# A change to a kernel

A Trainium2 kernel in raw Bass. Each change is traced through the code before it is run; then its result is given, and at the end why.

## The inputs

From the reference program:

~~~python
D_MODEL = 2048
BATCH = 1
SEQ = 512
DEPTH = 1
DEC_BATCH = 1
DEC_SEQ = 32
PAST_LEN = 256
CHUNK = 64
N_META = 16
MIX_WIDTH = D_MODEL
HEAD_DIM = 128
ATTN_WIDTH = MIX_WIDTH // 2
CONV_WIDTH = MIX_WIDTH - ATTN_WIDTH
N_HEADS = ATTN_WIDTH // HEAD_DIM
CONV_GROUP = 128
CONV_K = 3
D_FF = ((8 * D_MODEL // 3 + 255) // 256) * 256
IN_WIDTH = 3 * ATTN_WIDTH + 3 * CONV_WIDTH
SPLITS = [ATTN_WIDTH, 2 * ATTN_WIDTH, 3 * ATTN_WIDTH, 3 * ATTN_WIDTH + CONV_WIDTH, 3 * ATTN_WIDTH + 2 * CONV_WIDTH]
Q_BLOCK = 128
EPS = 1e-6
SB_SCALE = HEAD_DIM ** -0.5
kernel_name = "hymba_stickbreak_shortconv_stream_step"
_drawn_inputs = setup_inputs
def setup_inputs(seed: int = 0) -> dict:
    key = jax.random.key(seed)
    ks = jax.random.split(key, 20)
    f32 = jnp.float32
    def nrm(k, shape, scale):
        return jax.random.normal(k, shape, f32) * scale
    def gain(k, shape):
        return 1.0 + 0.05 * jax.random.normal(k, shape, f32)
    return {
        "x_prompt": nrm(ks[0], (BATCH, SEQ, D_MODEL), 1.0),
        "x_sample": nrm(ks[1], (DEC_BATCH, DEC_SEQ, D_MODEL), 1.0),
        "cache_k": nrm(ks[2], (DEPTH, DEC_BATCH, PAST_LEN, N_HEADS, HEAD_DIM), 1.0),
        "cache_v": nrm(ks[3], (DEPTH, DEC_BATCH, PAST_LEN, N_HEADS, HEAD_DIM), 1.0),
        "state_conv": nrm(ks[4], (DEPTH, DEC_BATCH, CONV_K - 1, CONV_WIDTH), 1.0),
        "meta": nrm(ks[5], (N_META, D_MODEL), 1.0),
        "w_in": nrm(ks[6], (DEPTH, D_MODEL, IN_WIDTH), D_MODEL ** -0.5),
        "w_out": nrm(ks[7], (DEPTH, MIX_WIDTH, D_MODEL), MIX_WIDTH ** -0.5),
        "conv_w": nrm(ks[8], (DEPTH, CONV_K, CONV_WIDTH), CONV_K ** -0.5),
        "g_pre_mix": gain(ks[9], (DEPTH, D_MODEL)),
        "g_post_mix": gain(ks[10], (DEPTH, D_MODEL)),
        "g_attn_out": gain(ks[11], (DEPTH, ATTN_WIDTH)),
        "g_conv_out": gain(ks[12], (DEPTH, CONV_WIDTH)),
        "g_pre_ffn": gain(ks[13], (DEPTH, D_MODEL)),
        "g_post_ffn": gain(ks[14], (DEPTH, D_MODEL)),
        "w_gate": nrm(ks[15], (DEPTH, D_MODEL, D_FF), D_MODEL ** -0.5),
        "w_up": nrm(ks[16], (DEPTH, D_MODEL, D_FF), D_MODEL ** -0.5),
        "w_down": nrm(ks[17], (DEPTH, D_FF, D_MODEL), D_FF ** -0.5),
    }
def setup_inputs(seed=0):
    import zlib
    import numpy as np
    out = dict(_drawn_inputs(seed))
    spreads = {}
    factors = {}
    for name, (base, spread) in spreads.items():
        noise = np.random.default_rng([zlib.crc32(name.encode()), seed]).standard_normal(out[name].shape)
        drawn = base * np.exp(spread * noise) if base else spread * noise
        out[name] = __import__('jax').numpy.asarray(drawn.astype(out[name].dtype))
    for name, factor in factors.items():
        out[name] = (out[name] * factor).astype(out[name].dtype)
    return out
~~~

## The kernel

This version passes the check below. Parts that the changes do not touch are left out, as marked.

~~~python
from contextlib import ExitStack
import concourse.bass as bass
from concourse import mybir
F32 = mybir.dt.float32
F32R = mybir.dt.float32r
ALU = mybir.AluOpType
ACT = mybir.ActivationFunctionType
P = 128
EPS = 1e-6
def build_layer(nc, x_prompt, x_sample, cache_k, cache_v, state_conv, meta, w_in, w_out, conv_w,
                g_pre_mix, g_post_mix, g_attn_out, g_conv_out, g_pre_ffn, g_post_ffn,
                w_gate, w_up, w_down,
# ... lines 13 to 17 left out
    TP = NMETA + SEQ
    TS = x_sample.shape[1]
    T = TP + TS
    HALF = T // 2
    LATE = slice(NMETA, T)
    LHALF = (T - NMETA) // 2
    KC = D // P
# ... lines 25 to 33 left out
    TK = 8
    LEAD = 3
    SLOTS = 4
# ... lines 37 to 42 left out
    KH = KC // 2
    TH = (T - NMETA) // 2
    TL = 2 * TH
    FF = DFF // P
    STEPS = FF
    RING_T = 4
    B11, B21, T2, T3, T1, T4, B22 = range(7)
    A11, A12, S2, S3, S1, A22, S4 = range(7)
# ... lines 51 to 72 left out
    with ExitStack() as ctx:
# ... lines 74 to 84 left out
        resid = misc[:, :].rearrange("p (c t) -> p c t", c=KC)
# ... lines 86 to 126 left out
        s2_raw = sb_at("s2_raw", 69632, [P, KH, TH])
        s1_raw = sb_at("s1_raw", 112640, [P, KH, TH])
# ... lines 129 to 132 left out
        m1, u2, m7 = ([sb_at(f"{name}_{odd}", (at, at_odd)[odd], [P, TH]) for odd in range(2)]
# ... lines 134 to 137 left out
        gate = sb_at("gate", 189440, [P, 4, TH])
# ... lines 139 to 169 left out
        ps = ctx.enter_context(nc.psum_tensor("ps", [P, 8, 512], F32))
# ... lines 171 to 255 left out
        x_normed = sem("x_normed")
        s_made = sem("s_made")
        xs_hi = sem("xs_hi")
        xs_lo = sem("xs_lo")
        panel_loaded = [sem(f"panel_loaded{j}") for j in range(3)]
        second_loaded = sem("second_loaded")
        t_made = sem("t_made")
        tile_hi = sem("tile_hi")
        tile_lo = sem("tile_lo")
        product_done = sem("product_done")
        m1_copied = sem("m1_copied")
        u2_copied = sem("u2_copied")
        m7_copied = sem("m7_copied")
        c11_made = sem("c11_made")
        c22_made = sem("c22_made")
        c21_made = sem("c21_made")
        silu_made = sem("silu_made")
# ... lines 273 to 339 left out
        def multiply(slot, nk, width, col, x_hi, x_lo, x_at, out, ks, first, last):
# ... lines 341 to 344 left out
            for k in ks:
                for w, x, begins, ends in ((hi, x_hi, first and k == 0, False), (hi, x_lo, False, False),
                                           (lo, x_hi, False, last and k == nk - 1)):
                    for h in range(2):
                        mm = nc.tensor.matmul(out[:, h, :], w[:, k, col:col + width],
                                              x[:, x_at + k, token + h * half:token + (h + 1) * half],
                                              start=begins, stop=ends)
            return mm
        w_in_v = w_in[0].rearrange("(k p) n -> p k n", p=P)
        w_out_v = w_out[0].rearrange("(k p) n -> p k n", p=P)
        gate_up = [w[0].rearrange("(k p) n -> p k n", p=P) for w in (w_gate, w_up)]
        w_down_v = w_down[0].rearrange("(j h p) n -> p h j n", h=2, p=P)
        LAST = STEPS - 1
        first_pair = [sum(KBS[:b]) for b in range(len(KBS) + 1)]
        PRE = 4
        def products_by(step, q):
# ... lines 361 to 370 stand in the diff
            if step == 0:
                return (panels[0], panel_loaded[0], 16) if half == 0 else (second_panel, second_loaded, 16)
            if step == 1:
                return panels[half], panel_loaded[half], (2 - half) * 16
            load = 2 * step + half
            slot = (load - 2) % 3
            return panels[slot], panel_loaded[slot], 16 * ((load - 2) // 3 + 1 + (slot == 0))
        def tile_shape(step):
            return (KH, P) if step < STEPS else (KBS[(step - STEPS) // NQ], 2 * P)
# ... lines 380 to 382 left out
        def panel_view(step, half):
            k, n = tile_shape(step)
            flat = panel_of(step, half)[0][:, :, :].rearrange("p k n -> p (k n)")
            return flat[:, 0:2 * k * n].rearrange("p (k n) -> p k n", n=2 * n)
        def block_of_weights(step, half, n):
            width = tile_shape(step)[1]
# ... lines 389 to 400 stand in the diff
            return ps[:, 4 * (step % 2) + "acb".index(letter), 0:TH]
        def quarter(buf, t, n):
            return buf[:, ((1, 2), (0, 3))[t][n], :]
        def down_banks(d, q):
            pair = {"a": 3 * (d % 2), "c": 1, "b": 2}["acababa"[q]]
            return ps[:, 2 * pair:2 * pair + 2, 0:TH]
# ... lines 407 to 409 left out
        def _(sp):
            xp = x_prompt[0]
            def load_x(h):
                f = slice(x_parts[h] * P, x_parts[h + 1] * P)
                sp.dma_start(x_tok[0][0:NMETA, f], meta[:, f]).then_inc(x_loaded[0][h], 16)
                sp.dma_start(x_tok[0][NMETA:P, f], xp[0:P - NMETA, f]).then_inc(x_loaded[0][h], 16)
                for j in range(1, QB):
                    sp.dma_start(x_tok[j][:, f], xp[j * P - NMETA:(j + 1) * P - NMETA, f])\
                      .then_inc(x_loaded[j][h], 16)
                sp.dma_start(x_tok[QB][0:TAIL, f], xp[SEQ - TAIL:SEQ, f]).then_inc(x_loaded[QB][h], 16)
                sp.dma_start(x_tok[QB][TAIL:TAIL + TS, f], x_sample[0][:, f]).then_inc(x_loaded[QB][h], 16)
            def load(phase, k, src):
                t = tile_no(phase, k)
                o = out_tile(phase, k)
                if o >= WIDER + 4:
                    sp.wait_ge(lo_ready, t - 3)
                elif o >= WIDER + 2:
                    sp.wait_ge(n1_ready, HEADS + GROUPS)
                elif not known(t) or t >= 2:
                    sp.wait_ge(lo_ready, t - 1)
                dst = raw_slot(phase, k).rearrange("p (k n) -> p k n", k=src.shape[-2])
                sp.dma_start(dst, src).then_inc(raw_loaded(phase, k)[0], 16)
# ... lines 432 to 451 left out
            for j in range(QB + 1):
                sp.wait_ge(x_loaded[j][2], 32 if j in (0, QB) else 16)
            for c in range(KC):
                if c in (8, 12):
                    load_first(c // 4)
                sp.wait_ge(h_left, c + 1)
                sp.wait_ge(h_right, c + 1)
                sp.dma_start(h_scr[:, c, :], h_ring[:, c % RING, :]).then_inc(h_stored[c % RING], 16)
# ... lines 460 to 472 left out
            sp.wait_ge(mixed, HEADS + GROUPS)
            sp.wait_ge(conv_stored, 32)
            sp.wait_ge(k_stored, 48 * HEADS)
            for j in range(2):
                sp.wait_ge(v_stored[j], 48 * HEADS // 2)
            for j in range(RING):
                sp.wait_ge(h_stored[j], 16 * (KC // RING))
            for q in range(2, KC):
                load_out(q)
                if q < 6:
                    c0 = 4 * (q - 2)
                    sp.dma_start(resid[:, c0:c0 + 4, :], h_scr[:, c0:c0 + 4, :]).then_inc(h_loaded, 16)
            for k in range(PRE):
                load((4, KC, T_OUT), k, gate_up[k // 2][:, TK * (k % 2):TK * (k % 2 + 1), 0:P])
            def load_panel(step, half):
                _, loaded, _ = panel_of(step, half)
                if step < STEPS:
                    src = gate_up[step % 2][:, KH * half:KH * (half + 1), step // 2 * 2 * P:(step // 2 + 1) * 2 * P]
                else:
                    b, m = (step - STEPS) // NQ, (step - STEPS) % NQ
                    src = w_down_v[:, half, first_pair[b]:first_pair[b + 1], 4 * P * m:4 * P * (m + 1)]
                sp.dma_start(panel_view(step, half), src).then_inc(loaded, 16)
            sp.wait_ge(lo_ready, T_FF)
            load_panel(0, 0)
            load_panel(0, 1)
            def store_hidden(j):
                sp.wait_ge(hid_split, j + 1)
                for part, src in enumerate((hid_hi, hid_lo)):
# ... lines 501 to 513 stand in the diff
                if step == LAST + 3:
                    store_hidden(FF // 2 - 1)
                if step > 3 and step % 2 == 0 and step // 2 - 2 < FF // 2 - 1:
                    store_hidden(step // 2 - 2)
                if step == ALL - NQ + 1:
                    sp.wait_ge(product_done, 7 * (ALL - NQ))
                    sp.dma_start(h2_back[:, :, :], h_scr[:, :, LATE]).then_inc(h2_back_loaded, 16)
            for u in range(UNITS):
                g, j = u // (QB + 1), u % (QB + 1)
                n, f = rows_of(j), slice(4 * P * g, 4 * P * (g + 1))
                sp.wait_ge(y_made, u + 1)
                out = y_prompt[0][j * P:(j + 1) * P, f] if j < QB else y_sample[0][:, f]
                sp.dma_start(out, y_tok[0:n, j, f]).then_inc(y_stored, 16)
            sp.wait_ge(y_stored, 16 * UNITS)
        @block.tensor
        def _(pe):
            acts = (act_hi, act_lo)
            halves_of_tile = (list(range(TK // 2)), list(range(TK // 2, TK)))
            def chunk(phase, k, no, points, late=False):
# ... lines 533 to 535 left out
                for half in range(2):
                    pe.wait_ge(lo_ready, tile_no(phase, k + half) + 1)
                    for part in range(2):
                        mm = multiply((k + half) % SLOTS, TK, P, 0, *acts, TK * half, out,
# ... lines 540 to 542 left out
                    mm.then_inc((first_used, chunk_done)[half], 1)
# ... lines 544 to 547 left out
            for c in range(KC + 3):
                if c < KC:
# ... lines 550 to 554 left out
                    for j in range(QB + 1):
# ... lines 556 to 558 left out
                        mm = turn(x_bank(c, j), x_tok[j][0:n, c * P:(c + 1) * P], n)
                    mm.then_inc(x_turned, 1)
# ... lines 561 to 563 left out
                if c >= 3:
# ... lines 565 to 568 left out
                    mm = multiply(k // TK, TK, P, 0, act_hi, act_lo, k // TK * TK, acc[0], [k % TK],
                                  k < TK, k >= TK)
                    if k % TK == TK - 1:
                        mm.then_inc((first_used, chunk_done)[k // TK], 1)
            pe.wait_ge(h_left, KC)
            pe.wait_ge(h_right, KC)
            def input_sums():
                pe.wait_ge(diag_ready, 1)
                for j in range(QB + 1):
                    n = P if j < QB else TAIL + TS
                    mm = nc.tensor.matmul((bank_a, bank_b)[j // 4][:, j % 4 * P:j % 4 * P + n], neg1[0:n, :],
                                          buf_e[0:n, j * P:j * P + n], start=j % 4 == 0, stop=True,
                                          skip_group_check=True)
                mm.then_inc(ms_ready, 1)
            def row_sums(added_up, made, total, square):
                pe.wait_ge(added_up, KC - 1)
                for part, x in enumerate((total, square)):
                    if part:
                        pe.wait_ge(made, KC)
                    for h, bank in enumerate((bank_a, bank_b)):
                        mm = nc.tensor.matmul(bank[:, 0:LHALF], neg1[:, :], x[:, h * LHALF:(h + 1) * LHALF],
                                              start=part == 0, stop=part == 1)
                mm.then_inc(ms_ready, 1)
# ... lines 592 to 660 left out
            def turn_cache(i, *bank_free):
                pe.wait_ge(kc_loaded, 16 * (i + 1))
                pe.wait_ge(*bank_free)
                for j in range(2):
                    mm = turn(bank_d[:, j * P:(j + 1) * P], kc_tok[:, j, :], P)
                mm.then_inc(kc_turned, 1)
            def turn_main(src, done, copied, bank_free):
                pe.wait_ge(*copied)
                pe.wait_ge(*bank_free)
                for j in range(QB):
                    mm = turn(bank_d[:, j * P:(j + 1) * P], src[:, j * P:(j + 1) * P], P)
                mm.then_inc(done, 1)
            def turn_ends(i):
                pe.wait_ge(k_copied, i + 1)
                for j, src in enumerate((vT, kT)):
                    turn(bank_d[0:TAIL, j * P:(j + 1) * P], src[:, MAIN:TP], P)
                    mm = turn(bank_d[0:TS, (2 + j) * P:(3 + j) * P], src[:, TP:T], P)
                mm.then_inc(ends_turned, 1)
# ... lines 679 to 744 left out
            def out_part(e, half, ks):
# ... lines 746 to 748 left out
                for k in ks:
                    c = TK * half + k
                    for w, part in ((hi, 0), (hi, 1), (lo, 0)):
                        x = mx_lo[t][:, (c + 1) % KC, :] if part else mx_hi[t][:, c, :]
                        mm = nc.tensor.matmul(ps[:, n % 4, 0:TH], w[:, k, :], x,
                                              start=c == 0 and w is hi and part == 0,
                                              stop=c == KC - 1 and w is lo, skip_group_check=True)
                if ks[-1] == TK - 1:
                    mm.then_inc((first_used, chunk_done)[half], 1)
            def out_sums(t):
                for part, (x, added_up) in enumerate(((buf_g[:, tokens_of(t)], (sq_added, (KC - 1) * (t + 1))),
# ... lines 760 to 762 left out
                    mm = nc.tensor.matmul(ps[:, 4 + 2 * t, 0:TH], neg1[:, :], x, start=part == 0, stop=part == 1)
                mm.then_inc(ms_ready, 1)
# ... lines 765 to 792 left out
            def pre_product(k):
                step, q = k // 2, k % 2
                pe.wait_ge(lo_ready, T_OUT + 4 * KC + k + 1)
                pe.wait_ge(xs_lo, 3 if q else 2)
                pe.wait_ge(out_copied, 2 * KC)
                hi, lo = (w[:, k, :].rearrange("p (k n) -> p k n", k=TK) for w in (w_hi, w_lo))
                for c in range(KH):
                    for w, part in ((hi, 0), (hi, 1), (lo, 0)):
                        mm = nc.tensor.matmul(step_bank(step, "ac"[q]), w[:, c, :], xs[q][:, part, c, :],
                                              start=c == 0 and w is hi and part == 0, stop=c == KH - 1 and w is lo,
                                              skip_group_check=True)
                mm.then_inc(product_done, 1)
            def h2_sums(g):
                pe.wait_ge(h2_squared, 4 + g + 1)
                for c in range(4 * g, 4 * g + 4):
                    mm = nc.tensor.matmul(ps[:, 7, 0:TH], neg1[:, :], h2_sq[1][:, c, :], start=c == 0, stop=c == KC - 1)
                if g == 3:
                    mm.then_inc(ms_ready, 1)
            def keep_busy(n, bank):
                for _ in range(n):
                    nc.tensor.matmul(ps[:, bank, 0:TH], neg1_r[:, :], xs[A11][:, 0, 0, :], start=True, stop=True,
                                     skip_group_check=True)
            def keep_busy_last(n):
                for _ in range(n):
                    nc.tensor.matmul(ps[:, 5, 0:2 * P], neg1_r[:, :], t_hi[:, 0, 0:2 * P], start=True, stop=True,
                                     skip_group_check=True)
            pe.wait_ge(ms_log, 3)
            for k in range(3):
                pre_product(k)
            for g in range(2):
                h2_sums(g)
            pre_product(3)
            for g in range(2, 4):
                h2_sums(g)
# ... lines 827 to 835 stand in the diff
                    for w, part in ((hi, 0), (hi, 1), (lo, 0)):
                        mm = nc.tensor.matmul(out, w[:, k, :], xs[x][:, part, k, :],
# ... lines 838 to 852 stand in the diff
                    if q == B21 and step >= 2:
                        pe.wait_ge(c11_made, step - 1)
                    if q == T2:
                        pe.wait_ge(m1_copied, step + 1)
                    if q == T3 and step >= 2:
                        pe.wait_ge(c21_made, step - 1)
                    if q == T1:
                        pe.wait_ge(u2_copied, step + 1)
                    if q == T4:
# ... lines 862 to 868 stand in the diff
                    i = ring(STEPS + d, q)
                    slot = XD_AT[(7 * b + q) % XD]
                    pe.wait_ge(tile_lo, i + 1)
                    if m == 0:
                        pe.wait_ge(xd_loaded[(7 * b + q) % XD], 32 * ((7 * b + q) // XD + 1))
                    if d == 0:
                        if q == B11:
                            pe.wait_ge(silu_made, 4 * (STEPS // 2))
                        if q == B21:
                            pe.wait_ge(c21_made, STEPS - 1)
                        if q == T3:
                            pe.wait_ge(c12_up, STEPS // 2)
                            pe.wait_ge(c11_made, STEPS)
                    if d == 1 and q == B11:
                        pe.wait_ge(c21_made, STEPS)
                    in_y = {B11: 7 * (d - 1), B21: 7 * (d - 1) + 2, T2: 7 * d + 1, T3: 7 * (d - 1) + 6,
                            T1: 7 * d + 3, T4: 7 * d + 4, B22: 7 * d + 5}[q]
# ... lines 886 to 889 left out
                    for n in range(2):
                        for k in range(KBS[b]):
                            for w, part in ((hi, 0), (hi, 1), (lo, 0)):
                                mm = nc.tensor.matmul(out[:, n, :], w[:, k, n * P:(n + 1) * P], xd[:, slot, part, k, :],
                                                      start=q in (B11, B21, T3) and k == 0 and w is hi and part == 0,
                                                      stop=k == KBS[b] - 1 and w is lo, skip_group_check=True)
                    mm.then_inc(product_done, 1)
            def token_sums(x, begins=False, ends=False):
                for j in range(QB + 1):
                    n = rows_of(j)
                    mm = nc.tensor.matmul(ps[0:n, 0, j:j + 1], x[:, j * P:j * P + n], neg1[:, 0:1],
                                          start=begins and j == 0, stop=ends, skip_group_check=True)
                return mm
            def turn_unit(u, is_y):
# ... lines 904 to 912 left out
                for c in range(4 * g, 4 * g + 4):
                    src = y_of(c) if is_y else h2_back[:, c, :]
                    mm = turn(turned_bank(u, is_y)[0:n, (c - 4 * g) * P:(c - 4 * g + 1) * P],
                              src[:, j * P:j * P + n], P)
                mm.then_inc((h_turned, y_turned)[is_y], 1)
# ... lines 918 to 923 left out
            token_sums(y_sq_sum, begins=True)
# ... lines 925 to 935 left out
        def _(act):
            A = nc.scalar.activation
# ... lines 938 to 953 left out
            def make_rstd(r):
                act.wait_ge(ms_ready, r + 1)
                if r:
                    out = rstd[:, tokens_of((r - 1) // 2)]
                    A(out, ps[:, 3 + r, 0:TH], ACT.Ln, scale=-1.0 / D, bias=eps[:, 0:1]).then_inc(ms_log, 1)
# ... lines 959 to 964 left out
                A(out, out, ACT.Exp, scale=-0.5).then_inc(rstd_ready, 1)
# ... lines 966 to 971 left out
            def norm_finish(n, bank=bank_d):
# ... lines 973 to 976 left out
                A(buf_e[:, LATE], buf_e[:, LATE], ACT.Exp, scale=-0.5).then_inc(norm_ready, 1)
# ... lines 978 to 985 left out
            def soft_finish(a):
                act.wait_ge(abs_ready, a + 1)
                A(soft, soft, ACT.Exp, scale=-1.0).then_inc(exp_ready, 1)
                act.wait_ge(exp_ready, a + 1)
                A(soft, soft, ACT.Ln, bias=1.0).then_inc(log_ready, 1)
            def softplus_high(a):
                act.wait_ge(sp_ready, a + 1)
                A(sp_hi, relu, ACT.Copy).then_inc(sp_hi_ready, 1)
# ... lines 994 to 998 left out
            def square_mix(src, n, ready):
                act.wait_ge(*ready)
                if not known(n) or n > 0:
                    act.wait_ge(mixed, n)
                A(buf_e[:, LATE], src[:, LATE], ACT.Square).then_inc(sq_ready, 1)
                act.wait_ge(sq_ready, n + 1)
                A(sq_hi, buf_e[:, NMETA:TP], ACT.Copy).then_inc(sq_hi_ready, 1)
            def square_row(src, out, made, added_up, c):
# ... lines 1007 to 1010 left out
                A(out, src, ACT.Square).then_inc(made, 1)
# ... lines 1012 to 1131 left out
            def mix_high(c):
                act.wait_ge(first_used, 3 * end)
                act.wait_ge(mixed, c + 1)
                nc.scalar.copy(mx_hi[0][:, c, :], wide_c[:, c, tokens_of(0)]).then_inc(mix_hi, 1)
            def mix_high_late(g):
                act.wait_ge(chunk_done, 3 * end)
                nc.scalar.copy(mx_hi[1][:, 4 * g:4 * g + 4, :], wide_c[:, 4 * g:4 * g + 4, tokens_of(1)])\
# ... lines 1139 to 1157 left out
            def x_block(c0, n, t):
                return resid[:, c0:c0 + n, tokens_of(t)]
            def x_high(x, src, *ready, k=0, n=KH):
                act.wait_ge(*ready)
                nc.scalar.copy(xs[x][:, 0, k:k + n, :], src).then_inc(xs_hi, 1)
            def square_stream(t, g):
                act.wait_ge(h2_made, 4 * t + g + 1)
                h = x_block(4 * g, 4, t)
                A(h2_sq[t][:, 4 * g:4 * g + 4, :], h, ACT.Square).then_inc(h2_squared, 1)
                act.dma_start(h_scr[:, 4 * g:4 * g + 4, tokens_of(t)], h).then_inc(h2_stored, 16)
            act.wait_ge(mixed, end)
            for e in range(2 * KC):
# ... lines 1170 to 1181 left out
                A(squares[n % 2][:, t * TH:(t + 1) * TH], ps[:, n % 4, 0:TH], ACT.Square).then_inc(sq_made, 1)
# ... lines 1183 to 1189 left out
                if e == KC + 11:
                    x_high(A11, x_block(0, KH // 2, 0), x_normed, 2, n=KH // 2)
                if e == KC + 12:
                    x_high(A11, x_block(KH // 2, KH // 2, 0), x_normed, 2, k=KH // 2, n=KH // 2)
                if e == KC + 13:
                    x_high(A12, x_block(KH, KH, 0), x_normed, 4)
            for ahead in range(4 * KC + LEAD - 2, OUT_T):
                round_weights((4, ahead // 4, T_OUT), ahead % 4)
# ... lines 1198 to 1204 stand in the diff
                    act.wait_ge(t_made, 4 * step + {T1: 1, T2: 2, T3: 3, T4: 4}[q])
                nc.scalar.copy(tile_of(t_hi, i), raw_tile(i)).then_inc(tile_hi, 1)
            make_rstd(3)
# ... lines 1208 to 1219 stand in the diff
            def finish_gate(step, j):
                silu(quarter(gate, 1, 0), (c21_made, step + 1))
                act.wait_ge(product_done, products_by(step, B22))
                A(quarter(gate, 0, 1), step_bank(step, "a"), ACT.Silu).then_inc(silu_made, 1)
            def copy_out(out, step, q, letter, made):
                act.wait_ge(product_done, products_by(step, q))
                if step >= 2:
                    if step % 2:
                        act.wait_ge(hid_made, step // 2)
                    else:
                        act.wait_ge({B11: c11_made, T2: c21_made, T3: c22_made}[q], step - 1)
                A(out[step % 2][:, :], step_bank(step, letter), ACT.Copy).then_inc(made, 1)
# ... lines 1232 to 1243 left out
            def load_hidden_after(step, q):
# ... lines 1245 to 1247 left out
                elif step == STEPS + 2 and 0 <= q < 5:
                    first = (7 + q,)
                for i in first:
                    act.wait_ge(product_done, 7 * LAST + i // 2 + 1)
                    load_hidden(i)
                d = step - STEPS
                if d >= 0 and d % NQ == NQ - 1 and 0 <= q < 7:
                    i = d // NQ * 7 + q + XD
# ... lines 1256 to 1274 stand in the diff
                if not is_gate and j:
                    round_hidden(j - 1)
# ... lines 1277 to 1292 stand in the diff
                tile_high(ring(step + 1, T2))
            def scale_chunk(c):
                A(y_of(c), y_of(c), ACT.Copy, scale=cols[:, C_POSTFFN + c:C_POSTFFN + c + 1]).then_inc(y_scaled, 1)
            def square_chunks(d, n):
                for c in (4 * (d % NQ) + 2 * n, 4 * (d % NQ) + 2 * n + 1):
                    act.wait_ge(y_added, 7 * d + 6 + n)
# ... lines 1299 to 1301 left out
            for d in range(DSTEPS):
                for q in range(3, 10):
                    if STEPS + d + q // 7 < ALL:
                        tile_high(ring(STEPS + d, q))
                    if d == 0 and q == 8:
                        round_hidden(FF // 2 - 1)
                    if q == 3:
                        load_hidden_after(STEPS + d - 1, 6)
                    else:
                        load_hidden_after(STEPS + d, q - 4)
                    if d > DSTEPS - NQ and q in (4, 6):
                        square_chunks(d - 1, q // 2 - 2)
            last = y_parts[1][:, LASTC - KH:, :]
# ... lines 1315 to 1317 left out
            A(y_sq_last[:, 2:4, tokens[1]], last[:, 2:4, tokens[1]], ACT.Square).then_inc(last_squared, 1)
# ... lines 1319 to 1324 left out
            A(y_sq_last[:, 2:4, tokens[0]], last[:, 2:4, tokens[0]], ACT.Square).then_inc(last_squared, 1)
# ... lines 1326 to 1328 left out
            def copy_h(u):
# ... lines 1330 to 1332 left out
                A(y_tok[0:n, j, 4 * P * g:4 * P * (g + 1)], turned_bank(u, 0)[0:n, :], ACT.Copy).then_inc(h_copied, 1)
            copy_h(0)
            act.wait_ge(ms_ready, 6)
            A(rstd_tok, ps[:, 0, 0:QB + 1], ACT.Ln, scale=-1.0 / D, bias=eps[:, 0:1]).then_inc(ms_log, 1)
            act.wait_ge(ms_log, 6)
            A(rstd_tok, rstd_tok, ACT.Exp, scale=-0.5).then_inc(rstd_ready, 1)
# ... lines 1339 to 1341 left out
        def _(dve):
# ... lines 1343 to 1371 left out
            def softplus(a):
                dve.wait_ge(log_ready, a + 1)
                V.tensor_tensor(relu, relu, soft, ALU.add).then_inc(sp_made, 1)
# ... lines 1375 to 1488 left out
            def group(p, u, i, first_pair=False):
                last, g, no = HEADS - 1, i - HEADS, 3 * i
                begins = first_pair and u == 0
# ... lines 1492 to 1564 left out
            def add_mix(t, g):
# ... lines 1566 to 1568 left out
                V.tensor_tensor(h, h, wide_c[:, 4 * g:4 * g + 4, tokens_of(t)], ALU.add).then_inc(h2_made, 1)
            def fold_squares(level):
# ... lines 1571 to 1573 left out
                V.tensor_tensor(x[:, 0:n, :], x[:, 0:n, :], x[:, n:2 * n, :], ALU.add).then_inc(h2_summed, 1)
            def normalize(t, c0, n):
# ... lines 1576 to 1579 left out
                last.then_inc(x_normed, 1)
            def x_rest(x, made, block, k=0, n=KH):
                dve.wait_ge(xs_hi, made)
                V.tensor_tensor(xs[x][:, 1, k:k + n, :], block, xs[x][:, 0, k:k + n, :].bitcast(F32), ALU.subtract)\
                    .then_inc(xs_lo, 1)
            def x_block(c0, t, k=0, n=KH):
                return resid[:, c0 + k:c0 + k + n, tokens_of(t)]
            for e in range(2 * KC):
# ... lines 1588 to 1595 left out
                V.tensor_scalar(wide_c[:, n, tokens_of(t)], ps[:, n % 4, 0:TH], column(n + C_POSTMIX), None, ALU.mult)\
# ... lines 1597 to 1616 left out
                if e == KC + 12:
                    x_rest(A11, 1, x_block(0, 0, 0, KH // 2), n=KH // 2)
                if e == KC + 13:
                    x_rest(A11, 2, x_block(0, 0, KH // 2, KH // 2), k=KH // 2, n=KH // 2)
                if e == KC + 14:
                    x_rest(A12, 3, x_block(KH, 0))
            for ahead in range(4 * KC + LEAD - 2, OUT_T):
                rest_of_weights((4, ahead // 4, T_OUT), ahead % 4)
            def tile_rest(i):
                dve.wait_ge(tile_hi, i + 1)
                V.tensor_tensor(tile_of(t_lo, i), raw_tile(i), tile_of(t_hi, i).bitcast(F32), ALU.subtract)\
                    .then_inc(tile_lo, 1)
            def combine(step, q):
                b11, b12 = (block_of_weights(step, 0, n) for n in range(2))
                b21, b22 = (block_of_weights(step, 1, n) for n in range(2))
                t2 = t2_of(step)
                if q == T1 and step < 2:
                    dve.wait_ge(*panel_of(step, 0)[1:])
                if q == T2:
                    dve.wait_ge(*panel_of(step, 1)[1:])
                    dve.wait_ge(t_made, 4 * step + 1)
                if q == T4:
                    dve.wait_ge(t_made, 4 * step + 2)
                out, x, y = {T1: (b11, b12, b11), T2: (t2, b22, b11), T3: (b12, b22, b12), T4: (b21, b21, t2)}[q]
                V.tensor_tensor(out, x, y, ALU.subtract).then_inc(t_made, 1)
            a11, a21 = (x_block(0, t) for t in range(2))
            a12, a22 = (x_block(KH, t) for t in range(2))
            for g in range(-1, 4):
                if g + 1 < 4:
                    scale_mix(1, g + 1)
                if g >= 0:
                    add_mix(1, g)
            combine(0, T1)
# ... lines 1650 to 1657 stand in the diff
                normalize(1, c, 4)
            dve.wait_ge(x_normed, 8)
            V.tensor_tensor(s1_raw[:, :, :], a21, a22, ALU.add).then_inc(s_made, 1)
# ... lines 1661 to 1670 stand in the diff
                dve.wait_ge(product_done, products_by(step, B21))
                dve.wait_ge(m1_copied, step + 1)
                if step >= 2 and step % 2 == 0:
                    dve.wait_ge(hid_made, step // 2)
                V.tensor_tensor(sum_of(step, m1, 0, 0), step_bank(step, "c"), m1[step % 2][:, :], ALU.add)\
                    .then_inc(c11_made, 1)
# ... lines 1677 to 1683 stand in the diff
                dve.wait_ge(u2_copied, step + 1)
                V.tensor_tensor(sum_of(step, u2, 1, 0), step_bank(step, "b"), u2[step % 2][:, :], ALU.add)\
                    .then_inc(c21_made, 1)
            def times_gate(step):
                dve.wait_ge(product_done, products_by(step, B22))
                dve.wait_ge(silu_made, 4 * (step // 2 + 1))
                if 1 < step < LAST:
                    dve.wait_ge(hid_stored, 32 * (step // 2))
                out = quarter(gate if step == LAST else hid, 0, 1)
                V.tensor_tensor(out, step_bank(step, "a"), quarter(gate, 0, 1), ALU.mult).then_inc(c12_up, 1)
            def times_gate_rest(step):
                dve.wait_ge(c21_made, step + 1)
                if step == LAST:
                    dve.wait_ge(hid_stored, 32 * (step // 2))
                    dve.wait_ge(c12_up, FF // 2)
                    V.tensor_copy(quarter(hid, 0, 1), quarter(gate, 0, 1))
                V.tensor_tensor(quarter(hid, 0, 0), m1[1][:, :], quarter(gate, 0, 0), ALU.mult)
                V.tensor_tensor(quarter(hid, 1, 1), m7[1][:, :], quarter(gate, 1, 1), ALU.mult)
                V.tensor_tensor(quarter(hid, 1, 0), u2[1][:, :], quarter(gate, 1, 0), ALU.mult).then_inc(hid_made, 1)
            d21, d11, d12, d22, s1, s2, s4 = (hid[:, h, :] for h in range(7))
            def hidden_sums(j):
                dve.wait_ge(hid_made, j + 1)
                V.tensor_tensor(s1, d21, d22, ALU.add).then_inc(hid_summed, 1)
                dve.wait_ge(hid_summed, 4 * j + 1)
                V.tensor_tensor(d21, d11, d21, ALU.subtract).then_inc(hid_summed, 1)
            def more_hidden_sums(j):
                V.tensor_tensor(s2, s1, d11, ALU.subtract).then_inc(hid_summed, 1)
                dve.wait_ge(hid_summed, 4 * j + 3)
                V.tensor_tensor(s4, d12, s2, ALU.subtract).then_inc(hid_summed, 1)
            def hidden_rest(j):
# ... lines 1714 to 1755 stand in the diff
            def take_down(d, q):
                t, n, before = {B11: (0, 0, None), B21: (0, 0, B11), T2: (1, 0, None), T3: (1, 1, None),
                                T1: (1, 1, T3), T4: (1, 0, T2), B22: (0, 1, None)}[q]
                c = 4 * (d % NQ) + 2 * n
                y = y_parts[c // KH][:, c % KH:c % KH + 2, t * TH:(t + 1) * TH]
                dve.wait_ge(product_done, 7 * (STEPS + d) + q + 1)
                if d == KH // 4 and q == B11:
# ... lines 1763 to 1769 left out
                else:
                    V.tensor_tensor(y, down_banks(d, q), y, ALU.add).then_inc(y_added, 1)
            for d in range(DSTEPS):
                step = STEPS + d
                more = step + 1 < ALL
                if d:
                    take_down(d - 1, B22)
# ... lines 1777 to 1779 left out
                tile_rest(ring(step, T3))
                combine(step, T4)
                if d == 0:
                    times_gate(LAST)
                take_down(d, B11)
                tile_rest(ring(step, T1))
                take_down(d, B21)
                tile_rest(ring(step, T4))
                if d == 1:
                    hidden_rest(FF // 2 - 1)
                take_down(d, T2)
                tile_rest(ring(step, B22))
# ... lines 1792 to 1794 left out
                take_down(d, T3)
                if d == 0:
                    more_hidden_sums(FF // 2 - 1)
                if more:
                    tile_rest(ring(step + 1, B11))
                    combine(step + 1, T1)
                take_down(d, T1)
                if more:
                    combine(step + 1, T2)
                    tile_rest(ring(step + 1, B21))
                take_down(d, T4)
                if more:
                    combine(step + 1, T3)
                    tile_rest(ring(step + 1, T2))
            take_down(DSTEPS - 1, B22)
            dve.wait_ge(y_squared, LASTC + 2)
            V.tensor_tensor(y_sq[0][:, :], y_sq[0][:, :], y_sq[1][:, :], ALU.add).then_inc(last_added, 1)
            dve.wait_ge(last_squared, 2)
            V.tensor_tensor(y_sq_last[:, 3, :], y_sq_last[:, 2, :], y_sq_last[:, 3, :], ALU.add).then_inc(last_added, 1)
            dve.wait_ge(last_added, 2)
            V.tensor_tensor(y_sq_last[:, 3, :], y_sq[0][:, :], y_sq_last[:, 3, :], ALU.add).then_inc(last_added, 1)
            dve.wait_ge(rstd_ready, 6)
            for u in range(UNITS):
# ... lines 1818 to 1821 left out
                V.scalar_tensor_tensor(out=y_tok[0:n, j, f], in0=turned_bank(u, 1)[0:n, :], scalar=rstd_tok[0:n, j:j + 1],
                                       in1=y_tok[0:n, j, f], op0=ALU.mult, op1=ALU.add).then_inc(y_made, 1)
# ... lines 1824 to 1832 left out
        def _(pool):
# ... lines 1834 to 1845 left out
            def mask(buf, made, ready, heads):
# ... lines 1847 to 1853 left out
                last.then_inc(ready, 1)
# ... lines 1855 to 1898 left out
~~~

## The check

Each version is built for the chip and then run in the instruction-level simulator with its race detector on. The run must end, and the outputs must be finite and agree with the reference within bounds. A version can fail by a data race, a semaphore race, a deadlock, NaN or inf, wrong values, a read of memory that it has not written, or a refusal by the build. The simulator fills memory that was never written with NaN and refuses most reads of bytes that still belong to an earlier tile.

## Change 1, to the kernel above

~~~diff
--- before.py
+++ after.py
@@ -361,10 +361,11 @@
             if step == 1 and q <= B21:
                 return q + 3
             return 7 * step + q + (3 if step == 0 and q > B21 else 1)
+        RAW5 = 5
         def ring(step, q):
-            return 7 * step + q - (2 if step == 0 else PRE)
+            return 7 * step + q - PRE - RAW5
         def step_of(i):
-            return (0, i + 2) if i < 5 else divmod(i + PRE, 7)
+            return divmod(i + PRE + RAW5, 7)
         def tokens_of(t):
             return slice(NMETA + t * TH, NMETA + (t + 1) * TH)
         def panel_of(step, half):
@@ -389,12 +390,13 @@
             return panel_view(step, half)[:, :, n * width:(n + 1) * width]
         def t2_of(step):
             return in_tile(t2_raw[:, :, :].rearrange("p k n -> p (k n)"), step)
-        def raw_tile(i):
-            step, q = step_of(i)
+        def raw_of(step, q):
             if q == T2:
                 return t2_of(step)
             half, n = {B11: (0, 0), T1: (0, 0), T3: (0, 1), B21: (1, 0), T4: (1, 0), B22: (1, 1)}[q]
             return block_of_weights(step, half, n)
+        def raw_tile(i):
+            return raw_of(*step_of(i))
         def tile_of(tiles, i):
             return in_tile(tiles[:, i % RING_T, :], step_of(i)[0])
         def step_bank(step, letter):
@@ -501,13 +503,14 @@
                     sp.dma_start(ff_scr[part][:, :, j, :], src[:, :, :].bitcast(F32)).then_inc(hid_stored, 16)
             for step in range(1, ALL):
                 if step == 1:
-                    sp.wait_ge(tile_lo, ring(0, T1) + 1)
+                    sp.wait_ge(product_done, products_by(0, T1))
                 elif step > 2:
                     sp.wait_ge(tile_lo, ring(step - 2, B22) + 1)
                 load_panel(step, 0)
                 if step == 1:
-                    sp.wait_ge(xs_lo, 6)
+                    sp.wait_ge(xs_lo, 5)
                     sp.wait_ge(s_made, 4)
+                    sp.wait_ge(product_done, products_by(0, T3))
                 else:
                     sp.wait_ge(tile_lo, ring(step - 1, T1) + 1)
                 load_panel(step, 1)
@@ -827,9 +830,8 @@
             keep_busy(36, 3)
             pe.wait_ge(rstd_ready, 5)
             keep_busy(68, 3)
-            for ready, n in (((s_made, 1), 18), ((s_made, 2), 16), ((xs_lo, 4), 16), ((s_made, 3), 15)):
-                pe.wait_ge(*ready)
-                keep_busy(n, 3)
+            pe.wait_ge(s_made, 1)
+            keep_busy(16, 3)
             def product(out, i, x, begins, ends):
                 hi, lo = tile_of(t_hi, i), tile_of(t_lo, i)
                 for k in range(KH):
@@ -838,15 +840,28 @@
                                               start=begins and k == 0 and w is hi and part == 0,
                                               stop=k == KH - 1 and w is lo, skip_group_check=True)
                 mm.then_inc(product_done, 1)
-            xs_needed = {A11: 1, A12: 3, S2: 5, S3: 6, S1: 7, A22: 4, S4: 8}
+            def raw_product(out, q, begins):
+                x = {S2: s2_raw[:, :, :], S3: resid[:, 0:KH, tokens_of(1)], S1: s1_raw[:, :, :],
+                     A22: resid[:, KH:KC, tokens_of(1)], S4: resid[:, KH:KC, tokens_of(0)]}[q]
+                w = raw_of(0, q)
+                for k in range(KH):
+                    mm = nc.tensor.matmul(out, w[:, k, :], x[:, k, :], start=begins and k == 0, stop=k == KH - 1,
+                                          skip_group_check=True)
+                mm.then_inc(product_done, 1)
+            xs_needed = {S2: 4, S3: 5, S1: 7, A22: 6, S4: 8}
             for step in range(STEPS):
                 j = step // 2
                 for q in range(7):
                     if step < 2 and q <= B21:
                         continue
                     i = ring(step, q)
-                    pe.wait_ge(tile_lo, i + 1)
                     if step == 0:
+                        pe.wait_ge(t_made, {T2: 2, T3: 3, T1: 1, T4: 4, B22: 4}[q])
+                        pe.wait_ge(*{S2: (s_made, 2), S3: (s_made, 3), S1: (s_made, 1), A22: (x_normed, 8),
+                                     S4: (s_made, 4)}[q])
+                    else:
+                        pe.wait_ge(tile_lo, i + 1)
+                    if step == 1:
                         pe.wait_ge(xs_lo, xs_needed[q])
                     if q == B11 and step >= 2:
                         pe.wait_ge(*((silu_made, 4 * j), (c12_up, j))[step % 2])
@@ -862,7 +877,10 @@
                         pe.wait_ge(m7_copied, step + 1)
                     if q == B22:
                         pe.wait_ge(c22_made, step + 1)
-                    product(step_bank(step, "acababa"[q]), i, q, q in (B11, B21, T3), True)
+                    if step == 0:
+                        raw_product(step_bank(step, "acababa"[q]), q, q == T3)
+                    else:
+                        product(step_bank(step, "acababa"[q]), i, q, q in (B11, B21, T3), True)
             for d in range(DSTEPS):
                 b, m = d // NQ, d % NQ
                 for q in range(7):
@@ -1198,7 +1216,7 @@
             def tile_high(i):
                 step, q = step_of(i)
                 if i >= RING_T:
-                    act.wait_ge(product_done, i + 1)
+                    act.wait_ge(product_done, i - RING_T + PRE + RAW5 + 1)
                 if q in (B11, B21):
                     act.wait_ge(*panel_of(step, q)[1:])
                 elif q != B22:
@@ -1208,12 +1226,7 @@
             for g in range(4):
                 square_stream(1, g)
             load_log_table(2)
-            for q in (T2, T3, T1):
-                tile_high(ring(0, q))
             make_rstd(4)
-            act.wait_ge(product_done, PRE)
-            x_high(A22, x_block(KH, KH, 1), x_normed, 8)
-            x_high(S2, s2_raw[:, :, :], s_made, 2)
             def silu(block, ready):
                 act.wait_ge(*ready)
                 A(block, block, ACT.Silu).then_inc(silu_made, 1)
@@ -1256,19 +1269,32 @@
                     if i < 7 * len(KBS):
                         act.wait_ge(product_done, 7 * step + q + 1)
                         load_hidden(i)
-            for step in range(STEPS):
+            copy_out(m1, 0, B11, "a", m1_copied)
+            act.wait_ge(product_done, PRE)
+            x_high(S2, s2_raw[:, :, :], s_made, 2)
+            x_high(S3, x_block(0, KH, 1), s_made, 3)
+            copy_out(u2, 0, T2, "a", u2_copied)
+            x_high(A22, x_block(KH, KH, 1), x_normed, 8)
+            copy_out(m7, 0, T3, "b", m7_copied)
+            act.wait_ge(xs_lo, 4)
+            x_high(S1, s1_raw[:, :, :], s_made, 4)
+            for q in (T2, T3, T1):
+                tile_high(ring(1, q))
+            act.wait_ge(product_done, products_by(0, B22))
+            act.wait_ge(xs_lo, 7)
+            x_high(S4, x_block(KH, KH, 0), s_made, 4)
+            silu(quarter(gate, 0, 0), (c11_made, 1))
+            act.wait_ge(c22_made, 1)
+            A(quarter(gate, 1, 1), m7[0][:, :], ACT.Silu).then_inc(silu_made, 1)
+            for step in range(1, STEPS):
                 is_gate, j = step % 2 == 0, step // 2
                 if not is_gate:
                     finish_gate(step - 1, j)
-                if step:
+                if step > 1:
                     tile_high(ring(step, T3))
-                if step == 0:
-                    x_high(S3, x_block(0, KH, 1), s_made, 3)
                 copy_out(m1, step, B11, "a", m1_copied)
-                if step:
+                if step > 1:
                     tile_high(ring(step, T1))
-                if step == 0:
-                    x_high(S1, s1_raw[:, :, :], s_made, 4)
                 load_hidden_after(step, 0)
                 tile_high(ring(step, T4))
                 load_hidden_after(step, 1)
@@ -1277,16 +1303,10 @@
                 copy_out(u2, step, T2, "a", u2_copied)
                 tile_high(ring(step, B22))
                 load_hidden_after(step, 2)
-                if step == 0:
-                    act.wait_ge(tile_lo, ring(0, B22) + 1)
-                    act.wait_ge(xs_lo, 7)
-                    x_high(S4, x_block(KH, KH, 0), s_made, 4)
                 copy_out(m7, step, T3, "b", m7_copied)
-                if step:
-                    tile_high(ring(step + 1, B11))
+                tile_high(ring(step + 1, B11))
                 load_hidden_after(step, 3)
-                if step:
-                    tile_high(ring(step + 1, B21))
+                tile_high(ring(step + 1, B21))
                 if is_gate:
                     silu(quarter(gate, 0, 0), (c11_made, step + 1))
                     silu(quarter(gate, 1, 1), (c22_made, step + 1))
@@ -1650,8 +1670,6 @@
             combine(0, T2)
             combine(0, T3)
             combine(0, T4)
-            for q in (T2, T3, T1):
-                tile_rest(ring(0, q))
             dve.wait_ge(rstd_ready, 5)
             dve.wait_ge(h2_stored, 16 * 8)
             for c in range(0, KC, 4):
@@ -1661,10 +1679,13 @@
             dve.wait_ge(product_done, PRE)
             dve.wait_ge(s_made, 1)
             V.tensor_tensor(s2_raw[:, :, :], s1_raw[:, :, :], a11, ALU.subtract).then_inc(s_made, 1)
-            x_rest(A22, 4, a22)
             V.tensor_tensor(a21, a11, a21, ALU.subtract).then_inc(s_made, 1)
-            x_rest(S2, 5, s2_raw[:, :, :])
+            dve.wait_ge(s_made, 2)
             V.tensor_tensor(a12, a12, s2_raw[:, :, :], ALU.subtract).then_inc(s_made, 1)
+            x_rest(S2, 4, s2_raw[:, :, :])
+            x_rest(S3, 5, a21)
+            x_rest(A22, 6, a22)
+            x_rest(S1, 7, s1_raw[:, :, :])
             def sum_of(step, up, t, n):
                 return up[1][:, :] if step % 2 else quarter(gate, t, n)
             def c11(step):
@@ -1677,7 +1698,7 @@
             def c22(step):
                 dve.wait_ge(product_done, products_by(step, T1))
                 dve.wait_ge(m7_copied, step + 1)
-                V.tensor_tensor(sum_of(step, m7, 1, 1), step_bank(step, "a"), m7[step % 2][:, :], ALU.add)\
+                V.tensor_tensor(sum_of(step, m7, 1, 1) if step else m7[0][:, :], step_bank(step, "a"), m7[step % 2][:, :], ALU.add)\
                     .then_inc(c22_made, 1)
             def c21(step):
                 dve.wait_ge(product_done, products_by(step, T4))
@@ -1714,42 +1735,44 @@
                 dve.wait_ge(hid_rounded, j + 1)
                 V.tensor_tensor(hid_lo[:, :, :], hid[:, :, :], hid_hi[:, :, :].bitcast(F32), ALU.subtract)\
                     .then_inc(hid_split, 1)
-            for step in range(STEPS):
-                after_up = step % 2 == 0 and step > 0
-                if step:
+            c22(0)
+            dve.wait_ge(product_done, products_by(0, T2))
+            for q in (T1, T2, T3):
+                combine(1, q)
+            for q in (T2, T3):
+                tile_rest(ring(1, q))
+            combine(1, T4)
+            tile_rest(ring(1, T1))
+            x_rest(S4, 8, a12)
+            dve.wait_ge(xs_lo, 8)
+            dve.wait_ge(product_done, products_by(0, B22))
+            c11(0)
+            c21(0)
+            for step in range(1, STEPS):
+                after_up = step % 2 == 0
+                if step > 1:
                     tile_rest(ring(step, T3))
                     combine(step, T4)
                 if after_up:
                     times_gate(step - 1)
-                if step == 0:
-                    x_rest(S3, 6, a21)
                 if step % 2 and step > 1:
                     hidden_sums(step // 2 - 1)
-                if step:
+                if step > 1:
                     tile_rest(ring(step, T1))
                 if step % 2 and step > 1:
                     more_hidden_sums(step // 2 - 1)
-                if step == 0:
-                    x_rest(S1, 7, s1_raw[:, :, :])
                 if after_up:
                     times_gate_rest(step - 1)
                 tile_rest(ring(step, T4))
-                if step:
-                    c11(step)
+                c11(step)
                 if step % 2 and step > 1:
                     hidden_rest(step // 2 - 1)
                 tile_rest(ring(step, B22))
-                if step == 0:
-                    x_rest(S4, 8, a12)
-                    dve.wait_ge(xs_lo, 8)
-                    c11(step)
-                if step:
-                    tile_rest(ring(step + 1, B11))
+                tile_rest(ring(step + 1, B11))
                 combine(step + 1, T1)
                 c22(step)
                 combine(step + 1, T2)
-                if step:
-                    tile_rest(ring(step + 1, B21))
+                tile_rest(ring(step + 1, B21))
                 c21(step)
                 combine(step + 1, T3)
                 tile_rest(ring(step + 1, T2))
~~~

### Trace

**1. Hunks, in order.**
- `ring`/`step_of`: offset becomes `PRE + RAW5` = 9, so step 0 has no tiles.
- `raw_of` is split from `raw_tile`.
- SP, step 1 loads: waits on `product_done`, `xs_lo` 5, `s_made` 4.
- PE: less `keep_busy` on bank 3. `raw_product` reads the step-0 weights, `s2_raw`, `s1_raw` and `resid`, and writes banks 0 and 2. `xs_needed` is renumbered.
- ACT: new `tile_high` threshold. Step-0 tiles are dropped and a prologue replaces the step-0 trip. `m7[0]` is read by Silu.
- DVE: step-0 `tile_rest` calls are dropped, the `x_rest` order is new, `c22(0)` writes `m7[0]`, and a prologue replaces the step-0 trip.

**2. Tile numbering.** `ring(1,T2)` = 7+2-9 = 0, and `step_of(0)` = divmod(9,7) = (1,2). ACT's order is T2, T3, T1 of step 1 (0, 1, 2), then in trip 1 T4 (3), B22 (4), `ring(2,B11)` (5), `ring(2,B21)` (6) and `ring(2,T2)` (7). Trip 2 starts with T3 = 8. DVE issues T2, T3, T1, then T4, B22, B11, B21, T2, which is the same sequence. The `if step > 1` guards skip exactly tiles 1 and 2. The first down trip continues with `ring(STEPS,T3)`. No number is skipped or repeated.

**3. Ring reuse.** Products 1 to 4 are the pre-products, and step 0 gives T2=5, T3=6, T1=7, T4=8, B22=9. Step 1's T2 is 10, so tile j is product j+10. Tile i replaces i-4 and must wait for i+6. The code gives `i - RING_T + PRE + RAW5 + 1` = i+6. At i=4 that is 10, the product of tile 0. The formula also holds in the down phase, where each step has seven products.

**4. Operands of `raw_product`.** Does fp32 mix with fp32r? The remainders are formed through `.bitcast(F32)` of the hi part, while raw weights, `s1_raw` and `resid` are used without a bitcast and the panels are DMA'd from plain fp32 tensors, so both operands appear to be F32. Output is 272 columns, under 512. `start` is true only for T3, which opens bank b. T2, T1, T4 and B22 add to sums whose bits are already set, as the Trainium skill's PSUM page describes for matmuls without `first_mm`. Bank a was opened by pre-product B11. The declarations of the panels, `t2_raw` and `misc`, and `sb_at` itself, are left out.

**5. Readiness of raw inputs.** T2 waits `t_made` 2 and `s_made` 2; T3 waits 3 and 3; T1 waits `s_made` 1; T4 waits `t_made` 4 and `x_normed` 8; B22 waits `s_made` 4. DVE makes `t_made` in the order T1, T2, T3, T4, and `s_made` in the order S1, S2, S3 (in `a21`), S4 (in `a12`). S4 reads `s2_raw`, and the new `dve.wait_ge(s_made, 2)` covers that same-engine read-after-write. Every value matches its producer.

**6. `xs` counts.** After A11 twice and A12 the count is 3. ACT then makes S2=4, S3=5, A22=6, S1=7, S4=8. DVE's `x_rest` arguments are 4, 5, 6, 7, 8 in the same order. `xs_needed` agrees for S2, S3, S1, A22 and S4, and index names coincide (S2=T2, A22=T4, S4=B22).

**7. Panel reload.** `load_panel(1,0)` replaces step 0's b11 and b12. Readers are raw T3 (6), raw T1 (7) and combines T1 to T3. The wait is `products_by(0, T1)` = 7, and PE passed `t_made` 3 before that. `load_panel(1,1)` formerly waited for S2 and S3 to be rounded and for `s_made` 4. Now `xs_lo` 5 means the same two, and `product_done` 6 adds their raw readers. `load_panel(2,1)` takes slot 0 and waits `ring(1,T1)+1` = 3, after tiles T3 and T1. `load_panel(3,0)` waits 5, after B22.

**8. `t2_raw`.** `combine(1,T2)` overwrites step 0's T2. Its raw product is 5, and DVE has waited for 7 in `c22(0)`. `combine(0,T4)` precedes it on DVE, and `combine(1,T2)` waits `t_made` 5, which covers it. The T4 combine of step 1 waits `t_made` 6.

**9. Buffers that the old waits protected.** The old `x_high(S4)` waited for step 0's B22 tile and `xs_lo` 7, a sign of overlap with `second_panel` and `s1_raw`. Now B22 is read raw by product 9 and `s1_raw` by product 7, and ACT waits `products_by(0, B22)` and `xs_lo` 7. `x_high(S1)` formerly had the S2 remainder finished through `s_made` 4. Since `x_rest(S2)` now comes after that increment, the added `xs_lo` 4 restores it, and `copy_out(u2, 0, ...)` has waited for product 5.

**10. `gate` and `m7[0]`.** The old `c22(0)` wrote `gate` after `xs_lo` 8. Now ACT writes `gate(1,1)` after `silu(..., (c11_made, 1))`, and `c11(0)` comes after DVE's waits for `xs_lo` 8 and product 9. Can step 2's `copy_out(m7)` overwrite `m7[0]` under the Silu? It waits for product 18, and PE passed `silu_made` 4 before B11 of step 2. Silu counts stay four: (0,0), (1,1), then two in `finish_gate(0)`.

**11. Earlier copies.** `copy_out(m1, 0, ...)` now precedes the `PRE` wait, but `make_rstd(4)` waits `ms_ready` 5, which follows `pre_product(3)` on PE, whose matmuls complete in order. `m7[0]` and `u2[0]` are also written earlier relative to S1 and S4 rounding. Their addresses are left out, so an overlap can be neither shown nor excluded.

**12. Deadlock walk.**
- DVE's `x_rest(S1)` needs `xs_hi` 7. ACT needs products 5 and 6 and `xs_lo` 4, and PE needs only `m1_copied` 1 plus DVE sums already issued.
- `c22(0)` needs product 7, which needs `u2_copied` 1, already made.
- SP then loads (1,0) and (1,1), and combines 1 proceed. ACT rounds T2, T3 and T1.
- PE's B22 needs `c22_made` 1, issued before those combines. Product 9 releases ACT to S4, DVE finishes `x_rest(S4)`, then `c11(0)` and `c21(0)`.
- Trip 1: `finish_gate(0)` has `c21_made` 1; `copy_out(m1,1)` needs product 3, and PE's T2 then runs. Tile 4 waits for product 10 and tile 5 for 11, neither depending on later tiles. No cycle closes.

**13. PSUM sharing.** `c22(0)` reads bank 0 after product 7, and B22 rewrites it only after `c22_made`. `c11(0)` reads bank 1 after all step-0 products; `c21(0)` reads bank 2 after product 8. `keep_busy` stays on bank 3, apart from these.

**14. Weighing.** Counts, reuse waits and order all check out. The riskiest new access is the late raw read of `s1_raw` and `second_panel` beneath `xs[S4]`; `act.wait_ge(product_done, products_by(0, B22))` closes it. The residual risk is the unseen placement of `u2[0]` and `m7[0]`. The forecast is a pass.

Verdict before the run: it passes the check (chance of passing: 80 in 100).

### Result

The version passed the check. It also gave the right result on a Trainium2 chip.

## Why change 1 passed

A near version deadlocked:

~~~text
DeadlockException: Deadlock detected!
simulate(): machine quiescent with 39 timeline(s) still parked — deadlock:
  Core 0: ACT waits for PE, PE waits for DVE, DVE waits for ACT.
  Core 0: ACT is stuck at I-21759 (EventSemaphore, just before kernel.py:1180): product_done (Se
~~~

From that version to this one:

~~~diff
--- before.py
+++ after.py
@@ -1285,5 +1285,6 @@
             x_high(S4, x_block(KH, KH, 0), s_made, 4)
             silu(quarter(gate, 0, 0), (c11_made, 1))
-            silu(quarter(gate, 1, 1), (c22_made, 1))
+            act.wait_ge(c22_made, 1)
+            A(quarter(gate, 1, 1), m7[0][:, :], ACT.Silu).then_inc(silu_made, 1)
             for step in range(1, STEPS):
                 is_gate, j = step % 2 == 0, step // 2
@@ -1698,5 +1699,5 @@
                 dve.wait_ge(product_done, products_by(step, T1))
                 dve.wait_ge(m7_copied, step + 1)
-                V.tensor_tensor(sum_of(step, m7, 1, 1), step_bank(step, "a"), m7[step % 2][:, :], ALU.add)\
+                V.tensor_tensor(sum_of(step, m7, 1, 1) if step else m7[0][:, :], step_bank(step, "a"), m7[step % 2][:, :], ALU.add)\
                     .then_inc(c22_made, 1)
             def c21(step):
@@ -1735,4 +1736,5 @@
                 V.tensor_tensor(hid_lo[:, :, :], hid[:, :, :], hid_hi[:, :, :].bitcast(F32), ALU.subtract)\
                     .then_inc(hid_split, 1)
+            c22(0)
             dve.wait_ge(product_done, products_by(0, T2))
             for q in (T1, T2, T3):
@@ -1746,5 +1748,4 @@
             dve.wait_ge(product_done, products_by(0, B22))
             c11(0)
-            c22(0)
             c21(0)
             for step in range(1, STEPS):
~~~

The place most easily broken is step 0's last product. The deciding rule comes from the code: PE runs `if q == B22:` / `pe.wait_ge(c22_made, step + 1)`, so product 9 (`products_by(0, B22)`) cannot start until DVE has made `c22(0)`.

In the near version `c22(0)` stood after `x_rest(S4, 8, a12)` and `c11(0)`:
- DVE stops in `x_rest(S4, 8, a12)` at `xs_hi` 8, which ACT makes.
- ACT's `x_high(S4, ...)` waits before that for `product_done` 9.
- PE waits for `c22_made` 1, which DVE has not reached.

This is the message's ring: ACT waits for PE, PE for DVE, DVE for ACT, with ACT stuck on `product_done`. The value is cut off in the message, so 9 and this wait are likely, not printed. Even past `x_rest`, DVE's own wait for product 9 would have stopped it.

Here `c22(0)` stands first. It needs only product 7 and `m7_copied` 1. The latter needs product 6, and neither needs S4, so B22 is released.

The move makes the result earlier than `xs_lo` 8, the wait that formerly preceded the write to `gate`. The sum therefore goes to `m7[0][:, :]`, and ACT puts it in `gate` only after `c11_made` 1. That an early write to `gate` would do harm is likely an overlap with left-out addresses; not run.

The trace in hindsight. Step 12 decided it: "PE's B22 needs `c22_made` 1, issued before those combines", with product 7 behind it. That is exactly the edge whose other order deadlocked. The step leaves out that `c22(0)` also waits for `m7_copied` 1, which product 6 satisfies. Step 10 closes the companion change through `m7[0]`.

Step 4 (operand types), step 9 (what lies under `xs[S4]`) and step 11 (addresses of `u2[0]` and `m7[0]`) rest on left-out lines. The pass settles for this version that the build accepts the raw operands and that the earlier copies do no damage the check sees; the chip run gave the right result too. Step 14 ranked the S4 rounding as riskiest, while the near version broke at the place of `c22(0)`.

To carry over. When a loop's first trip is rewritten as a hand-ordered prologue on several engines, check for each wait on a late product that everything this product waits for is issued earlier on its own queue. If a result is moved earlier to meet that, check that its destination is free at the new time.
